# A change to a kernel

A Trainium2 kernel in raw Bass. Each change is traced through the code before it is run; then its result is given, and at the end why.

## The inputs

From the reference program:

~~~python
D_MODEL = 2048
BATCH = 1
SEQ = 256
DEPTH = 2
CTX_LEN = 256
GRID_W = 64
N_EVEN = (DEPTH + 1) // 2
N_ODD = DEPTH // 2
ADA_CHUNKS = 6
NORM_EPS = 1e-6
A_WIDTH = D_MODEL // 2
A_HEAD_DIM = 64
A_HEADS = A_WIDTH // (2 * A_HEAD_DIM)
ROPE_BASE = 10000.0
Q_BLOCK = 128
B_WIDTH = D_MODEL - A_WIDTH
B_HEAD_DIM = 64
B_HEADS = B_WIDTH // B_HEAD_DIM
DECAY_LORA = 64
ICLR_LORA = 64
GATE_LORA = 160
GN_EPS = 64e-5
B_COLS = 3 * B_WIDTH + 2 * DECAY_LORA + 2 * ICLR_LORA + GATE_LORA
IN_COLS = 3 * A_WIDTH + B_COLS
CONV_WIDTH = 31
CONV_CH = D_MODEL
D_FF = 4 * D_MODEL
kernel_name = 'hybrid_diffattn_rwkv7_conformer_dit'
~~~

The reference program's inputs, by name, type and shape:

~~~text
x: float32 [1, 256, 2048]
c: float32 [1, 2048]
ctx: float32 [1, 256, 2048]
c_ctx: float32 [2048]
ada_w: float32 [2, 2048, 12288]
ada_b: float32 [2, 12288]
norm1_g: float32 [2, 2048]
norm2_g: float32 [2, 2048]
mlp_w1: float32 [2, 2048, 8192]
mlp_w2: float32 [2, 8192, 2048]
mix_in_w: float32 [1, 2048, 6560]
mix_out_w: float32 [1, 2048, 2048]
q_norm_g: float32 [1, 64]
k_norm_g: float32 [1, 64]
lambda_q1: float32 [1, 64]
lambda_k1: float32 [1, 64]
lambda_q2: float32 [1, 64]
lambda_k2: float32 [1, 64]
subln_g: float32 [1, 128]
shift_mu: float32 [1, 3488]
decay_w0: float32 [1, 2, 1024]
decay_up: float32 [1, 2, 64, 1024]
iclr_a0: float32 [1, 2, 1024]
iclr_up: float32 [1, 2, 64, 1024]
gate_up: float32 [1, 160, 1024]
k_k: float32 [1, 1024]
k_a: float32 [1, 1024]
r_k: float32 [1, 16, 64]
gn_w: float32 [1, 1024]
gn_b: float32 [1, 1024]
conv_pw1_w: float32 [1, 2048, 4096]
conv_pw1_b: float32 [1, 4096]
conv_dw_w: float32 [1, 31, 2048]
conv_dw_b: float32 [1, 2048]
conv_ln_g: float32 [1, 2048]
conv_ln_b: float32 [1, 2048]
conv_pw2_w: float32 [1, 2048, 2048]
conv_pw2_b: float32 [1, 2048]
~~~

## The kernel

This version passes the check below. Parts that the changes do not touch are left out, as marked.

~~~python
from contextlib import ExitStack
import itertools
import numpy as np
import concourse.bass as bass
from concourse import mybir
ALU = mybir.AluOpType
ACT = mybir.ActivationFunctionType
F32 = mybir.dt.float32
F32R = mybir.dt.float32r
AX_X = mybir.AxisListType.X
P = 128
D = 2048
KT = D // P
# ... lines 14 to 16 left out
NB = 512
CHUNK = 4
NCH = KT // CHUNK
AW = 1024
HEADS = 8
HD = 64
# ... lines 23 to 34 left out
LEVELS = 6
# ... lines 36 to 80 left out
        self.eng.wait_ge(self.sem, self.base + self.n)
    def link(self, ins):
        self.inc(ins)
        self.wait()
    def enter(self, i, per):
        self.start, self.per = self.base + self.n, per
        self.base, self.n = i * per + self.start, 0
    def leave(self, trips):
        assert self.n == self.per, ("steps per iteration", self.n)
        self.base, self.n = self.start + trips * self.per, 0
def rows_of(v):
    return v.rearrange("(j p) -> j p", p=P)
P0 = dict(n1g0=0, n1g1=16, n2g0=32, n2g1=48, dwb=64, lng=80, lnb=96)
P0_ROWS = 112
P1 = dict(pw1b=0, mu=32, a0=60, kk=76, ka=84, rk=92, gnw=100, gnb=108)
P1_ROWS = 116
(C_MR, C_MK, C_MV, C_A0, C_A1, C_KK, C_KA, C_RK, C_GW, C_GB) = range(10)
C_HR, C_OR, C_OKA = 10, 13, 16
C_N = 17
# ... lines 100 to 110 stand in the diff
    def __init__(self, reg, off):
        self.reg, self.off = reg, off
    def n(self, per, c=0):
        return self.reg * per + (self.off * per + c)
    def ds(self, n, first=0):
        return bass.ds(self.reg * n + (self.off * n + first), n)
    def next(self):
        return Pass(self.reg, self.off + 1)
    def last(self):
        return Pass(self.reg, self.off - 1)
def rwkv_memory(nc):
    t = {}
    with ExitStack() as s:
        def sb(name, *shape, dt=F32):
            t[name] = s.enter_context(nc.sbuf_tensor("rw_" + name, list(shape), dt))
        sb("smask", P, 2, 4 * P)
        sb("lmask", P, LEVELS, 2, HB)
        sb("tri", P, 2, P + 1)
        sb("blk", P, P)
# ... lines 130 to 190 left out
def build_trunk(nc, a, out):
    with ExitStack() as top:
# ... lines 193 to 201 left out
        raw = sb(top, "raw", [P, NCH, CHUNK, NB])
# ... lines 203 to 230 left out
        with ExitStack() as s:
            split_hi = sb(s, "split_hi", [P, NCH, CHUNK, NB], F32R)
            split_lo = sb(s, "split_lo", [P, NCH, CHUNK, NB], F32R)
# ... lines 234 to 250 left out
            with ExitStack() as t:
                gpad = sb(t, "gpad", [P, KT, SEQ + 2 * PADW])
                cu = sb(t, "cu", [P, KT, SEQ])
        rw, at = rwkv_memory(nc)
        stage = hbuf[:, 0, :].rearrange("p (b n) -> p b n", n=NB)
        turn = hbuf[:, 1, 0:2 * NB].rearrange("p (s n) -> p s n", n=NB)
        table = lambda n: hbuf[:, 1, 2 * NB + n * P:2 * NB + (n + 1) * P].rearrange("p (t d) -> p t d", d=HD)
        cos_k, sin_k, cos_q, sin_q = table(0), table(1), table(2), table(3)
        gain_k, gain_q = table(4)[:, 0, :], table(4)[:, 1, :]
        head_k = hbuf[:, 1, 0:4 * P].rearrange("p (t n) -> p t n", n=P)
        head_q = hbuf[:, 1, 4 * P:6 * P].rearrange("p (t n) -> p t n", n=P)
        lq = hbuf[:, 1, 2 * NB + 5 * P:2 * NB + 7 * P].rearrange("p (i d) -> p i d", d=HD)
        turn_ss, turn_std = hbuf[:, 1, 4 * NB - P:4 * NB - P + 16], hbuf[:, 1, 4 * NB - P + 16:4 * NB - P + 32]
        sub, lam = hbuf[:, 1, 4 * NB - P + 32:4 * NB - P + 33], hbuf[:, 1, 4 * NB - P + 40:4 * NB - P + 48]
        raw_in = [sem(f"raw_in{c}") for c in range(NCH)]
        hi_done, lo_done = sem("hi_done"), sem("lo_done")
        pe_chunk = sem("pe_chunk")
        pe_ada = sem("pe_ada")
        ada_part = sem("ada_part")
        ada_st = sem("ada_st")
# ... lines 271 to 277 stand in the diff
        COLS = P0_ROWS + P1_ROWS + 2 * 96
        cst_in, cv_in, rows_in, x_in = sem("cst_in"), sem("cv_in"), sem("rows_in"), sem("x_in")
        init_done, sig_done, s_ready = sem("init_done"), sem("sig_done"), sem("s_ready")
        pt_ps, pt_ok = sem("pt_ps"), sem("pt_ok")
        xt_ok = sem("xt_ok")
        ADA_ORDER = [0, 4, 1, 5, 2, 6, 3, 7]
        mt_ps, cols_ok = sem("mt_ps"), sem("cols_ok")
        norm_std, norm_xn, tr_ps, tr_ts, tr_hi, tr_lo = (sem(n) for n in ("norm_std", "norm_xn", "tr_ps", "tr_ts", "tr_hi", "tr_lo"))
        norm_sq, norm_sum = sem("norm_sq"), sem("norm_sum")
        mix_ev_a, mix_ev_d = sem("mix_ev_a"), sem("mix_ev_d")
        mix_st = [sem(f"mix_st{b}") for b in range(4)]
        dve_s, act_s = sem("dve_steps"), sem("act_steps")
        bar = sem("stage_end")
        gate_in = sem("gate_in")
        out_done = sem("out_done")
        pool_go = sem("pool_go")
        w = {"in": a["mix_in_w"][0], "out": a["mix_out_w"][0], "pw1": a["conv_pw1_w"][0], "pw2": a["conv_pw2_w"][0]}
        def ada_src(layer, col):
            return a["ada_w"][layer].rearrange("(p k) n -> p k n", k=KT)[:, :, bass.ds(col, NB)]
        def weight_src(mat, col, n=NB, row=0):
            return mat[bass.ds(row, D), bass.ds(col, n)].rearrange("(k p) n -> p k n", p=P)
        def send(sp, src, n, before, between=None):
            for c in range(NCH):
                if before is not None:
                    kind, i = before
                    if kind == "product":
                        sp.wait_ge(hi_done, i * 4 + (c + 1))
                        sp.wait_ge(lo_done, i * 4 + (c + 1))
                    else:
                        sp.wait_ge(pe_ada, i * 4 + (c + 1))
                sp.dma_start(raw[:, c, :, 0:n], src[:, c * CHUNK:(c + 1) * CHUNK, :]).then_inc(raw_in[c], 16)
                if between:
                    between(c)
        def send_ada(sp, layer, col, before):
            send(sp, ada_src(layer, col), NB, before)
        def pe_ada_chunk(pe, q, b, c, acc, evicted=None):
            if c == 0 and evicted is not None:
                pe.wait_ge(ada_part, evicted)
            pe.wait_ge(raw_in[c], b * 16 + 16)
            for kk in range(CHUNK):
                mm = pe.matmul(ps[32 * kk:32 * kk + 32, ADA_ACC[acc], :], s32[:, c * CHUNK + kk, :], raw[:, c, kk, :],
                               start=(c == 0), stop=(c == NCH - 1))
            mm.then_inc(pe_ada, 1)
# ... lines 321 to 328 left out
        def act_ada(act, layer, col, q, slot, stored, acc):
            act.wait_ge(pe_ada, q * 4 + 4)
            act.wait_ge(ada_st, stored)
            nc.scalar.activation(part[:, slot, :], ps[:, ADA_ACC[acc], :], ACT.Copy).then_inc(ada_part, 1)
            act.wait_ge(ada_part, q + 1)
            act.dma_start(mod_d[layer, :, bass.ds(col, NB)], part[0:P:32, slot, :]).then_inc(ada_st, 16)
        def act_split(act, m, b, n=NB, behind=None, chunks=range(NCH)):
            for c in chunks:
# ... lines 337 to 339 left out
                nc.scalar.activation(split_hi[:, c, :, 0:n], raw[:, c, :, 0:n], ACT.Copy).then_inc(hi_done, 1)
                if behind:
                    behind(c)
        def dve_split(dve, m, chunks=range(NCH), n=NB):
            for c in chunks:
                dve_split_chunk(dve, m, c, n)
        def dve_split_chunk(dve, m, c, n=NB):
            dve.wait_ge(hi_done, m * 4 + (c + 1))
            nc.vector.tensor_tensor(split_lo[:, c, :, 0:n], raw[:, c, :, 0:n], split_hi[:, c, :, 0:n],
                                    ALU.subtract).then_inc(lo_done, 1)
        def pe_product(pe, m, groups, before_chunk=None, bank_free=None):
            for c in range(NCH):
                if before_chunk:
                    before_chunk(c)
                pe.wait_ge(hi_done, m * 4 + (c + 1))
                pe.wait_ge(lo_done, m * 4 + (c + 1))
# ... lines 356 to 370 left out
        def pe_joined(pe, m, base, before_chunk=None, bank_free=None):
            for c in range(NCH):
                if before_chunk:
                    before_chunk(c)
                pe.wait_ge(hi_done, m * 4 + (c + 1))
                pe.wait_ge(lo_done, m * 4 + (c + 1))
# ... lines 377 to 387 left out
        def pe_transposes(pe, n0, src, tiles):
            per = NB // (tiles * P)
            for i in range(KT // per):
# ... lines 391 to 393 left out
                for j in range(per):
                    for t in range(tiles):
                        k = i * per + j
                        o = (j * tiles + t) * P
                        tr = pe.transpose(ps[:, n % 4, o:o + P], src[:, t, k * P:(k + 1) * P], ident[:, :])
# ... lines 399 to 444 left out
        def act_first_split(act, c):
            act.wait_ge(raw_in[c], ADA_A * 16 + 16)
            act.wait_ge(norm_xn, 1)
            nc.scalar.activation(split_hi[:, c, :, :], raw[:, c, :, :], ACT.Copy).then_inc(hi_done, 1)
        HELD = range(NCH - 1)
# ... lines 450 to 515 left out
            steps.link(nc.vector.reciprocal(small[:, 8:8 + tiles], small[:, 4:4 + tiles]))
            for t in range(tiles):
                ins = nc.vector.tensor_scalar(xn[:, t, :], x[:, t, :], small[:, 8 + t:9 + t], None, ALU.mult)
            ins.then_inc(norm_xn, 1)
        def mod_columns(pe, n):
            for m in range(n):
                mm = pe.matmul(ps[:, 6, 32 * m:32 * m + 32], mrow[:, m, :], sel[:, :], start=True, stop=True)
            mm.then_inc(mt_ps, 1)
        def parts_of(layer, chunk):
            return 4 if (layer, chunk) in PARTED else 1
        def load_mod_rows(pool, m, layer, chunk):
            for o in range(2):
                for g in range(parts_of(layer, chunk + o)):
                    r0, col = 32 * g + 16 * o, (chunk + o) * D
                    pool.dma_start(mrow[r0:r0 + 16, m, :], rows_of(mod_d[layer, g, col:col + D])).then_inc(rows_in, 16)
        GATES = [(0, 2), (0, 5), (1, 2), (1, 5)]
        GATE_END = [sum(16 + 16 * parts_of(*x) for x in GATES[:n + 1]) for n in range(4)] + [0]
        def gate_bias(pool, l, c):
            pool.dma_start(gate[:, :], a["ada_b"][l:l + 1, c * D:(c + 1) * D].to_broadcast([P, D])).then_inc(gate_in, 16)
# ... lines 535 to 541 stand in the diff
            eng.wait_ge(bar, 4 * n)
        def mix_bank(m, lane):
            return lane + 4 * (m % 2)
        def mix_out(m):
            if m < 6:
                tts = [2, 3] if m < 2 else [0, 1, 2, 3]
                banks = [0, 2] if m < 2 else [0, 1, 2, 3]
                return [(b, qkv_d[t * P:(t + 1) * P, m * NB:(m + 1) * NB], P, 0) for b, t in zip(banks, tts)]
            res = []
            for j in range(4):
                r0 = (m - 6) * NB + j * P
                rows = min(P, B_COLS - r0)
                t0 = SEQ if m < 8 or r0 >= GL0 else 0
                res.append((j, rwkv_d[r0:r0 + rows, t0:TOK], rows, t0))
            return res
        def mix_groups(m):
            g = []
            for b, dst, rows, t0 in mix_out(m):
                if m < 6:
                    t = (2 + b // 2) if m < 2 else b
                    g.append((False, (0, NB), lambda k, t=t: mx_hi[:, k, t * P:(t + 1) * P],
                              lambda k, t=t: mx_lo[:, k, t * P:(t + 1) * P], ps[:, mix_bank(m, b), :], True))
                else:
                    g.append((True, (b * P, (b + 1) * P), lambda k, t0=t0: mx_hi[:, k, t0:TOK],
                              lambda k, t0=t0: mx_lo[:, k, t0:TOK], ps[:, mix_bank(m, b), 0:TOK - t0], True))
            return g
        def evacuated(m, bank):
# ... lines 569 to 582 stand in the diff
                M_STEPS.append(min(M_STEPS[-1] + STEP_RATE[m], ADA_M * KT))
# ... lines 584 to 590 stand in the diff
        def load_piece(sp, n):
            b, k = divmod(n, KT)
            layer, col = mix_ada(b)
            if n >= M_BUF:
                sp.wait_ge(macc_ok, n - M_BUF + 1)
            sp.dma_start(piece[n % M_BUF], ada_src(layer, col)[:, k, :]).then_inc(piece_in[n % M_BUF], 16)
        def piece_step(dve, n):
            b, k = divmod(n, KT)
            acc, scale = macc[b % 3], s32[:, k, 0:1]
            dve.wait_ge(piece_in[n % M_BUF], 16 * (n // M_BUF + 1))
            if k == 0:
                if b >= 3:
                    dve.wait_ge(mrow_ps, b - 2)
                nc.vector.tensor_scalar(acc, piece[n % M_BUF], scale, None, ALU.mult).then_inc(macc_ok, 1)
            else:
                dve.wait_ge(macc_ok, n)
                nc.vector.scalar_tensor_tensor(out=acc, in0=piece[n % M_BUF], scalar=scale, in1=acc,
                                               op0=ALU.mult, op1=ALU.add).then_inc(macc_ok, 1)
# ... lines 609 to 615 stand in the diff
            act.wait_ge(mrow_ps, b + 1)
            act.wait_ge(mrow_st, 16 * b)
            nc.scalar.activation(mline, ps[:, mix_bank(m + 1, c - 1), 0:P], ACT.Copy).then_inc(mrow_ok, 1)
            act.wait_ge(mrow_ok, b + 1)
            store_rows(act, layer, col, mline).then_inc(mrow_st, 16)
        def stored(m, bank):
            return sum(1 for n in range(m + 1) for b, *_ in mix_out(n) if b == bank)
        def stage_free(m, bank):
            if m <= 4:
                return turn_st, 32 * sum(1 for t in TURNS if t[0] < m)
            return mix_st[bank], 16 * (stored(m, bank) - stored(3, bank) - 1)
        at_cst, at_lam = sem("at_cst"), sem("at_lam")
        at_qk_in, at_v_in = sem("at_qk_in"), sem("at_v_in")
        at_sq, at_ss, at_std, at_rp = sem("at_sq"), sem("at_ss"), sem("at_std"), sem("at_rp")
        turn_st, at_head_in = sem("turn_st"), sem("at_head_in")
        at_tp, at_kT, at_qT = (sem(n) for n in ("at_tp", "at_kT", "at_qT"))
        at_sc, at_mx, at_e, at_p, at_pt, at_pT_a, at_pT_d = (sem(n) for n in ("at_sc", "at_mx", "at_e", "at_p", "at_pt", "at_pT_a", "at_pT_d"))
        at_o, at_std2, at_on, at_ot, at_y = (sem(n) for n in ("at_o", "at_std2", "at_on", "at_ot", "at_y"))
        SC_BANKS = [2, 3, 6, 7]
# ... lines 635 to 641 left out
        def turn_squares(act, n):
            m, (b0, b1) = TURNS[n]
            act.wait_ge(mix_ev_a if b0 < 2 else mix_ev_d, evacuated(m, b0))
            act.wait_ge(mix_ev_a if b1 < 2 else mix_ev_d, evacuated(m, b1))
# ... lines 646 to 740 left out
        def rwkv_pool(pool, first):
            R = rw["rkv"]
            def load_inputs(x):
                pool.wait_ge(rws["v"], x.n(1, 1))
                pool.wait_ge(rws["z_ps"], x.n(2, 2))
                pool.wait_ge(rws["a_ps"], x.n(2, 2))
                pool.sem_inc(pool_go, 1)
                for j, r0 in ((1, AW), (2, 2 * AW)):
                    pool.dma_start(R[:, j, :, 1:SEQ + 1], rwkv_d[x.ds(P, r0), :].rearrange("p (s t) -> p s t", s=2)).then_inc(rws["in"], 16)
                pool.dma_start(R[:, 0, 1, 1:SEQ + 1], rwkv_d[x.ds(P), SEQ:TOK]).then_inc(rws["in"], 16)
                pool.dma_start(rw["wup"][0:HD, :, :], a["decay_up"][0].rearrange("d r n -> r d n")[:, :, x.ds(P)]).then_inc(rws["in"], 16)
                pool.dma_start(rw["aup"][:, :], a["iclr_up"][0].rearrange("d r n -> (d r) n")[:, x.ds(P)]).then_inc(rws["in"], 16)
                pool.dma_start(rw["wup"][HD:HD + 1, :, :], a["decay_w0"][:, :, x.ds(P)]).then_inc(rws["in"], 16)
            def load_gate_up(x):
                pool.wait_ge(rws["g_ps"], x.n(1, 1))
                pool.sem_inc(pool_go, 1)
                pool.dma_start(rw["gup"][:, 0, :], a["gate_up"][0, 0:P, x.ds(P)]).then_inc(rws["gin"], 16)
                pool.dma_start(rw["gup"][0:32, 1, :], a["gate_up"][0, P:GATE, x.ds(P)]).then_inc(rws["gin"], 16)
            if first:
                load_inputs(Pass(0, 0))
                return
            stage_end(pool, 2)
            with pool.Fori(0, HEADS - 1) as i:
# ... lines 764 to 770 stand in the diff
            for j, r0 in enumerate((WL0, AL0)):
                act.dma_start(lora_in[:, j, :, 1:SEQ + 1], rwkv_d[r0:r0 + P, :].rearrange("p (s t) -> p s t", s=2)).then_inc(rws["lora"], 16)
            act.dma_start(gate_rows[:, 0, 1:SEQ + 1], rwkv_d[GL0:GL0 + P, SEQ:TOK]).then_inc(rws["lora"], 16)
            act.dma_start(gate_rows[0:32, 1, 1:SEQ + 1], rwkv_d[GL0 + P:GL0 + GATE, SEQ:TOK]).then_inc(rws["lora"], 16)
        def act_lora_squash(act):
            W = rws
            act.wait_ge(W["init"], 1)
            nc.scalar.activation(rw["th"][:, 0, :], rw["t12"][:, 0, :], ACT.Tanh).then_inc(W["cst2"], 1)
            act.wait_ge(W["cst2"], 1)
            act.dma_start(rw["th"][0:HD, 1, :], rw["th"][HD:P, 0, :]).then_inc(W["th"], 16)
            act.wait_ge(W["init"], 2)
            nc.scalar.activation(rw["sg"][:, 0, :], rw["t12"][:, 1, 0:SEQ], ACT.Sigmoid).then_inc(W["cst2"], 1)
            nc.scalar.activation(rw["sg"][0:32, 1, :], rw["t12"][0:32, 1, SEQ:TOK], ACT.Sigmoid).then_inc(W["cst2"], 1)
        def act_constant_loads(act):
            for n in ("tri", "blk", "smask", "lmask"):
                t = rw[n]
                dst = t[:, :] if n == "blk" else (t[:, :, :, :] if n == "lmask" else t[:, :, :])
                src = a[n]
                if n == "smask" or n == "tri":
                    src = src.rearrange("p (d n) -> p d n", d=2)
                if n == "lmask":
                    src = src.rearrange("p (l d n) -> p l d n", l=LEVELS, d=2)
                act.dma_start(dst, src).then_inc(rws["cst"], 16)
        def rwkv_act(act, steps, attention):
# ... lines 795 to 810 left out
            def exponentials(x, ns):
                for n in ns:
                    d, pr = n // 2, n % 2
                    act.wait_ge(W["cum_ps"], x.n(4, n + 1))
                    src = ps[:, prep_bank(x, 5 + n), 0:2 * (P + 1)].rearrange("p (t s) -> p t s", t=2)
                    nc.scalar.activation(rw["ep"][:, d, 2 * pr:2 * pr + 2, :], src, ACT.Exp, scale=-C_DECAY)
                    nc.scalar.activation(rw["en"][:, d, 2 * pr:2 * pr + 2, :], src, ACT.Exp, scale=C_DECAY).then_inc(W["cum"], 1)
# ... lines 818 to 937 left out
        def dve_lora(dve, steps, part):
# ... lines 939 to 942 left out
            def shift(dst, src, tmp, half_mu, one_mu):
                steps.link(V.tensor_tensor(tmp, src[..., 0:SEQ], src[..., 2:SEQ + 2], ALU.add))
                steps.link(V.tensor_scalar(tmp, tmp, half_mu, None, ALU.mult))
                return V.scalar_tensor_tensor(out=dst, in0=src[..., 1:SEQ + 1], scalar=one_mu, in1=tmp, op0=ALU.mult, op1=ALU.add)
# ... lines 947 to 963 left out
        def rwkv_dve(dve, steps, attention):
# ... lines 965 to 977 left out
            def shift_sum(dst, src):
                steps.inc(V.tensor_tensor(dst, src[..., 0:SEQ], src[..., 2:SEQ + 2], ALU.add))
# ... lines 980 to 982 left out
            def shift_mix(dst, src, tmp, n):
                steps.wait()
                return V.scalar_tensor_tensor(out=dst, in0=src[..., 1:SEQ + 1], scalar=cur[:, C_OR + n:C_OR + n + 1], in1=tmp,
# ... lines 986 to 1167 left out
            def scan(x, last):
                for c in range(4):
# ... lines 1170 to 1177 left out
                    src = ps[:, 3, 0:2 * HD].rearrange("p (d s) -> p d s", d=2)
                    new, old = sp[:, c % 2, :, :], sp[:, 1 - c % 2, :, :]
                    if c:
                        steps.link(V.tensor_tensor(new, src, old, ALU.add))
                        src = new
                    for d in range(2):
                        ins = V.tensor_scalar(new[:, d, :], src[:, d, :], rw["pm"][:, d, c, 0:1], None, ALU.mult)
# ... lines 1185 to 1242 left out
        def rwkv_pe(pe, attention):
            W = rws
            R = rw
# ... lines 1246 to 1272 left out
            def turn(x, n):
# ... lines 1274 to 1279 left out
                d, src = (n - 1) // 2, R["kh"] if n % 2 else R["bh"]
                for t in range(4):
                    tile = R["v"][:, t * P:(t + 1) * P] if n == 0 else src[:, d, t, :]
# ... lines 1283 to 1523 left out
        M_OUT, M_MLP0 = MIX_M, MIX_M + 4
# ... lines 1525 to 1527 left out
        B_OFF = Q_ALL
# ... lines 1529 to 1540 left out
        MROW_LOADS = sum(parts_of(l, c + o) for l, c in ((0, 3), (1, 0)) for o in range(2))
# ... lines 1542 to 1551 left out
        for t in range(NCH * 32):
            L_STEPS.append(min(L_STEPS[-1] + (2, 2, 2, 1, 3, 2, 3, 2)[t // 16 % 2 * 4 + t % NCH], ADA_L * KT))
        L_SUM = {}
        for b in range(ADA_L):
            f = next(t for t in range(NCH * 32) if L_STEPS[t + 1] >= (b + 1) * KT)
            L_SUM[-(-(f + 1) // NCH)] = b
# ... lines 1558 to 1563 left out
        def late_step(dve, n):
# ... lines 1565 to 1567 left out
            if k == 0:
                if b >= 2:
                    dve.wait_ge(mrow_ps, ADA_M + b - 1)
# ... lines 1571 to 1575 left out
        def late_sum(pe, m, b):
            i, k = divmod(m, 8)
            pe.wait_ge(macc_ok, MIX_STEPS + (b + 1) * KT)
            if k == 0:
                pe.wait_ge(res_ps, 4 * i + 3)
                pe.wait_ge(tr_ts, TR0 + 8)
            elif k < 6:
                pe.wait_ge(sum_ok, 4 * i + min(k, 4))
            else:
                pe.wait_ge(res_ps, 4 * i + 5)
            if b:
                pe.wait_ge(mrow_ok, ADA_M + b)
            pe_partition_sums(pe, L_BANK[k], lacc[:, b % 2, :]).then_inc(mrow_ps, 1)
        def late_rows(act, m, b):
            act.wait_ge(mrow_ps, ADA_M + b + 1)
            if b:
                act.wait_ge(mrow_st, 16 * (ADA_M + b))
            nc.scalar.activation(lrow, ps[:, L_BANK[m % 8], 0:P], ACT.Copy).then_inc(mrow_ok, 1)
            act.wait_ge(mrow_ok, ADA_M + b + 1)
            store_rows(act, 1, 2 * D + b * NB, lrow).then_inc(mrow_st, 16)
# ... lines 1596 to 1602 stand in the diff
                        m = 8 * i + k
                        s_w = weight_src(a["mlp_w1"][l], i * D + k * NB) if k < 4 else weight_src(a["mlp_w2"][l], (k - 4) * NB, NB, i * D)
                        send(sp, s_w, NB, src(m0 + m))
            mlp(0, M_MLP0)
            for n in range(8):
                send(sp, weight_src(w["pw1"], n // 2 * NB + n % 2 * D), NB, src(M_PW1 + n))
            for n in range(4):
                send(sp, weight_src(w["pw2"], n * NB), NB, src(M_PW2 + n))
            mlp(1, M_MLP1)
            for k in range(4):
                sp.wait_ge(res_add, 36 + k + 1)
                sp.dma_start(out[0, :, k * NB:(k + 1) * NB].rearrange("(t p) n -> p t n", p=P), hbuf[:, :, k * NB:(k + 1) * NB]).then_inc(out_done, 16)
# ... lines 1615 to 1621 stand in the diff
            pool.dma_start(hbuf[:, :, :], a["x"][0].rearrange("(t p) d -> p t d", p=P)).then_inc(rest_in, 16)
            pool.wait_ge(mrow_zero, 1)
            load_mod_rows(pool, 0, 0, 3)
            load_mod_rows(pool, 1, 1, 0)
            for j, (n, (l, c)) in enumerate(((4, (0, 5)), (20, (1, 2)), (24, (1, 5)))):
                pool.wait_ge(res_add, n)
                if n == 4:
                    pool.wait_ge(mt_ps, 1)
                    for b in range(L_BUF):
                        load_late(pool, b)
                if n == 20:
                    pool.wait_ge(mrow_st, 16 * (ADA_M + ADA_L))
                gate_bias(pool, l, c)
                for g in range(parts_of(l, c)):
                    gate_part(pool, j + 1, l, c, g)
                if n == 4:
                    for b in range(L_BUF, ADA_L * KT):
                        load_late(pool, b)
                if n == 20:
# ... lines 1641 to 1645 left out
        def act_rest(act, steps):
# ... lines 1647 to 1651 left out
            act_split(act, M_OUT, M_OUT + B_OFF, NB, lambda c: rows_high(c + 1))
            for e in range(4):
                act_split(act, M_OUT + e + 1, M_OUT + e + 1 + B_OFF, chunks=HELD if e == 3 else range(NCH))
                if e:
                    act_squares(act, steps, e - 1, e)
            def norm(q, tr0, m):
                act_squares(act, steps, 3, (4, 20, 24)[q - 1])
                act_deviation(act, steps, q)
                act_split(act, m, m + B_OFF, chunks=[NCH - 1])
                act_high(act, tr0, 2, lambda i: xa_hi[:, 2 * i:2 * i + 2, :])
            def mlp_quarter(i, m0, abase, rbase, last, squares=False):
                for k in range(8):
                    m = i * 8 + (m0 + k)
                    if not (last and k == 7):
                        act_split(act, m + 1, m + (1 + B_OFF), NB,
                                  (lambda c, r=8 * i + k: late_rows(act, r, L_SUM[r]) if c == 2 and r in L_SUM else None) if squares else None,
                                  HELD if squares and (i, k) == (Q4 - 1, 7) else range(NCH))
# ... lines 1669 to 1683 left out
            for n in range(8):
# ... lines 1685 to 1689 left out
                for j in range(4):
                    src = ps[:, 4 + 2 * (n % 2) + j // 2, (j % 2) * SEQ:(j % 2 + 1) * SEQ]
                    bias = col_of("pw1b", (n % 2) * KT + 4 * b + j)
                    if n % 2 == 0:
                        ins = nc.scalar.activation(quad(tmpa[:, :, :])[:, j, :], src, ACT.Identity, bias=bias)
                    else:
                        ins = nc.scalar.activation(gpad[:, 4 * b + j, PADW:PADW + SEQ], src, ACT.Sigmoid, bias=bias)
# ... lines 1697 to 1716 left out
            for n in range(4):
                act_split(act, M_PW2 + n + 1, M_PW2 + n + 1 + B_OFF, chunks=HELD if n == 3 else range(NCH))
# ... lines 1719 to 1723 left out
        def dve_rest(dve, steps):
# ... lines 1725 to 1740 left out
            for c in range(4):
# ... lines 1742 to 1744 left out
                dve_split_chunk(dve, M_OUT, c)
# ... lines 1746 to 1756 left out
            def norm(q, tr0, o, m):
                if q == 2:
                    dve.wait_ge(mrow_st, 16 * (ADA_M + ADA_L))
                dve_rdiag(dve, q, steps)
                dve_split_chunk(dve, m, NCH - 1)
# ... lines 1762 to 1766 left out
            def mlp_quarter(i, m0, abase, rbase, last):
                for k in range(8):
                    m = i * 8 + (m0 + k)
                    if not (last and k == 7):
                        for c in HELD if m0 == M_MLP0 and (i, k) == (Q4 - 1, 7) else range(NCH):
# ... lines 1772 to 1794 left out
            for e in range(4):
                dve_split(dve, M_OUT + e + 1, HELD if e == 3 else range(NCH))
                residual(M_OUT + e, e)
# ... lines 1798 to 1832 left out
            for n in range(8):
                if n >= 2 and n % 2 == 0:
                    gate_block(n // 2 - 1)
                for c in range(NCH):
# ... lines 1837 to 1870 left out
            for n in range(4):
                dve_split(dve, M_PW2 + n + 1, HELD if n == 3 else range(NCH))
# ... lines 1873 to 1879 left out
        def pe_rest(pe):
# ... lines 1881 to 1884 left out
            for e in range(4):
# ... lines 1886 to 1889 left out
                pe_product(pe, M_OUT + e, token_groups(e % 2, xa_hi, xa_lo), ready,
# ... lines 1891 to 1903 left out
            def mlp(m0, abase, rbase, tr0):
                for i in range(Q4):
                    for k in range(8):
                        r = 8 * i + k
                        def rows_kept(r=r):
                            if m0 == M_MLP0 and sum(1 for x in L_SUM if x < r):
                                pe.wait_ge(mrow_ok, ADA_M + sum(1 for x in L_SUM if x < r))
# ... lines 1911 to 1935 left out
            pe.wait_ge(mrow_ok, ADA_M + ADA_L)
# ... lines 1937 to 1989 left out
        def _(sp):
            sp.dma_start(cvec[:, 0, :], a["c"].rearrange("a (p k) -> p (a k)", k=KT)).then_inc(cv_in, 16)
            sp.dma_start(cvec[:, 1, :], a["c_ctx"].rearrange("(p k) -> p k", k=KT)).then_inc(cv_in, 16)
            sp.dma_start(ident[:, :], a["ident"]).then_inc(cst_in, 16)
            sp.dma_start(sel[:, :], a["sel"]).then_inc(cst_in, 16)
            sp.dma_start(x4[:, 0:2, :], a["ctx"][0].rearrange("(t p) d -> p t d", p=P)).then_inc(x_in, 16)
            sp.dma_start(x4[:, 2:4, :], a["x"][0].rearrange("(t p) d -> p t d", p=P)).then_inc(x_in, 16)
            for q in range(ADA_A):
                send_ada(sp, 0, ADA_ORDER[q] * NB, ("ada", q - 1) if q else None)
            for m in range(MIX_M):
                n = min(NB, IN_COLS - m * NB)
                def pieces(c, m=m):
                    if m == 1 and c == 0:
                        sp.wait_ge(tr_lo, 16)
                        sp.wait_ge(col_ps, ADA_A)
                        sp.wait_ge(pt_ok, 1)
                        for k in range(M_BUF):
                            load_piece(sp, k)
                    elif m > 1:
                        t = 4 * (m - 2) + c
                        for k in range(M_STEPS[t] + M_BUF, min(M_STEPS[t + 1] + M_BUF, ADA_M * KT)):
                            load_piece(sp, k)
# ... lines 2012 to 2022 stand in the diff
            pool.wait_ge(init_done, 1)
            rows = [(0, "n1g0", a["norm1_g"][0]), (0, "n1g1", a["norm1_g"][1]), (0, "n2g0", a["norm2_g"][0]),
                    (0, "n2g1", a["norm2_g"][1]), (0, "dwb", a["conv_dw_b"][0]), (0, "lng", a["conv_ln_g"][0]),
                    (0, "lnb", a["conv_ln_b"][0]), (1, "pw1b", a["conv_pw1_b"][0]),
                    (1, "mu", a["shift_mu"][0, 0:27 * P]), (1, "a0", a["iclr_a0"][0].rearrange("d n -> (d n)")),
                    (1, "kk", a["k_k"][0]), (1, "ka", a["k_a"][0]), (1, "rk", a["r_k"][0].rearrange("h n -> (h n)")),
                    (1, "gnw", a["gn_w"][0]), (1, "gnb", a["gn_b"][0])]
            for t, name, v in rows:
                r0 = (P0 if t == 0 else P1)[name]
                pool.dma_start(prow[t][r0:r0 + v.shape[0] // P, :], rows_of(v)).then_inc(rows_in, 16)
            pool.dma_start(prow[1][P1["mu"] + 27:P1["mu"] + 28, 0:32], a["shift_mu"][0:1, 27 * P:B_COLS]).then_inc(rows_in, 16)
            pool.dma_start(dwr, a["conv_dw_w"][0]).then_inc(rows_in, 16)
            for l in range(2):
                pool.dma_start(brow[l][0:96, :], rows_of(a["ada_b"][l])).then_inc(rows_in, 16)
            for src, dst in ((a["cos"], cos_k), (a["sin"], sin_k)):
                pool.dma_start(dst, src.rearrange("p (a n) -> p a n", a=4)[:, 0:2, 0:HD]).then_inc(at_cst, 16)
            pool.dma_start(gain_k, a["k_norm_g"].to_broadcast([P, HD])).then_inc(at_cst, 16)
            pool.dma_start(gain_q, a["q_norm_g"].to_broadcast([P, HD])).then_inc(at_cst, 16)
            for i, n in enumerate(("lambda_q1", "lambda_k1", "lambda_q2", "lambda_k2")):
# ... lines 2042 to 2052 left out
            for b in range(4):
                pool.wait_ge(mix_st[b], 16 * (stored(MIX_M - 1, b) - stored(3, b)))
# ... lines 2055 to 2066 left out
        def _(act):
# ... lines 2068 to 2073 left out
            for q in range(ADA_A):
# ... lines 2075 to 2097 left out
            for m in range(MIX_M):
                if m + 1 < MIX_M:
                    act_split(act, m + 1, ADA_A + m + 1, min(NB, IN_COLS - (m + 1) * NB), lambda c, m=m: rows_at(m, c))
                else:
                    for c in range(NCH):
                        rows_at(m, c)
                act.wait_ge(pe_chunk, 4 * m + 4)
                for b, dst, r, t0 in mix_out(m):
                    if b < 2:
# ... lines 2107 to 2109 left out
                        nc.scalar.activation(stage[:, b, 0:n], ps[:, mix_bank(m, b), 0:n], ACT.Copy).then_inc(mix_ev_a, 1)
                for b, dst, r, t0 in mix_out(m) if m >= 4 else []:
                    act.wait_ge(mix_ev_a if b < 2 else mix_ev_d, evacuated(m, b))
# ... lines 2113 to 2147 left out
            def attention(first_rates, first_decays, first_exponentials):
                keys(0)
                for n in range(HEADS + 1):
                    if n < HEADS:
                        exponentials(n, (0, 1, 2))
                    if n:
                        first_turned(n - 1)
                    if n == HEADS:
                        first_decays()
                    if n < HEADS:
                        exponentials(n, (3,))
                    if n:
                        squares(n - 1)
                    if n + 1 < HEADS:
                        keys(n + 1)
                    if n:
                        root(n - 1)
                    if n == 5:
                        act_lora_squash(act)
                    elif n == 3:
# ... lines 2168 to 2175 stand in the diff
            act_rest(act, steps)
        @block.vector
        def _(dve):
            steps = Steps(dve, dve_s)
            steps.inc(nc.vector.memset(s32[:, :, :], 0.0))
            steps.inc(nc.vector.memset(ones[:, :], 1.0))
            steps.inc(nc.vector.memset(epsc[:, 0:1], NORM_EPS))
            steps.inc(nc.vector.memset(epsc[:, 1:2], GN_EPS))
            steps.link(nc.vector.memset(hbuf[:, 0, 0:4 * P], 0.0))
            nc.vector.memset(small[:, :], 0.0).then_inc(init_done, 1)
            dve.wait_ge(sig_done, 1)
            dve.wait_ge(cv_in, 32)
            for i in range(2):
                nc.vector.tensor_tensor(s32[:, :, i], cvec[:, i, :], cvec[:, 2 + i, :], ALU.mult).then_inc(s_ready, 1)
            dve.wait_ge(s_ready, 2)
            steps.inc(nc.vector.tensor_tensor(cvec[:, 3, :], cvec[:, 0, :], cvec[:, 2, :], ALU.mult))
            dve_scale(dve, 0, steps, x4, xn4, 4)
            dve.wait_ge(pt_ps, 1)
            steps.inc(nc.vector.tensor_copy(pcol[:, 0, 0:P0_ROWS], ps[:, 6, 0:P0_ROWS]))
# ... lines 2195 to 2212 left out
            for m in range(MIX_M):
                for c in range(NCH):
                    if m + 1 < MIX_M:
# ... lines 2216 to 2230 left out
                for b, dst, r, t0 in mix_out(m):
                    if b >= 2:
# ... lines 2233 to 2235 left out
                        nc.vector.tensor_copy(stage[:, b, 0:n], ps[:, mix_bank(m, b), 0:n]).then_inc(mix_ev_d, 1)
# ... lines 2237 to 2311 left out
        def _(pe):
# ... lines 2313 to 2315 left out
            for q in range(ADA_A):
                for c in range(NCH):
                    pe_ada_chunk(pe, q, q, c, q % 2, q - 1 if q >= 2 else None)
# ... lines 2319 to 2334 left out
            pe_ada_columns(pe, ADA_A - 1)
            for m in range(MIX_M):
                gs = mix_groups(m)
                banks = [b for b, *_ in mix_out(m)]
                def bank_free(g, m=m, banks=banks):
# ... lines 2340 to 2343 left out
                    elif m == 1:
                        pe.wait_ge(ada_part, ADA_A)
                        pe.wait_ge(tr_ts, 16)
                    elif m > 1:
                        b = banks[g]
                        last = max((n for n in range(m - 2, -1, -2) if any(x[0] == b for x in mix_out(n))), default=None)
                        if last is not None:
                            pe.wait_ge(mix_ev_a if b < 2 else mix_ev_d, evacuated(last, b))
# ... lines 2352 to 2363 left out
                elif i < 4:
                    pe.wait_ge(at_qk_in, 32)
                else:
                    pe.wait_ge(at_head_in, 80)
                k, q = (head_k, head_q) if i == 0 else (A["k"][:, :, i * P:(i + 1) * P], A["q"][:, :, i * P:(i + 1) * P])
                if i >= 2:
                    pe.wait_ge(at_pT_a, i - 1)
                    pe.wait_ge(at_pT_d, i - 1)
                for t in range(4):
                    tr = pe.transpose(ps[:, 0, t * P:(t + 1) * P], k[:, t, :], ident[:, :])
                tr.then_inc(at_tp, 1)
                for t in range(2):
                    tr = pe.transpose(ps[:, 1, t * P:(t + 1) * P], q[:, t, :], ident[:, :])
                tr.then_inc(at_tp, 1)
            def scores(i):
                pe.wait_ge(at_kT, i + 1)
                pe.wait_ge(at_qT, i + 1)
                if i:
                    pe.wait_ge(at_e, i * 4)
# ... lines 2383 to 2390 stand in the diff
                    for k in range(4):
                        tr = pe.transpose(ps[:, k // 2, (k % 2) * SEQ + t * P:(k % 2) * SEQ + (t + 1) * P],
                                          A["p"][:, t, k * P:(k + 1) * P], ident[:, :])
                tr.then_inc(at_pt, 1)
            def values(i):
                pe.wait_ge(at_pT_a, i + 1)
                pe.wait_ge(at_pT_d, i + 1)
                pe.wait_ge(at_v_in, 16)
                if i:
                    pe.wait_ge(at_y, i)
                for t in range(2):
                    for k in range(4):
                        mm = pe.matmul(ps[:, 5, t * P:(t + 1) * P], A["pT"][:, k, t * P:(t + 1) * P], A["v"][:, k, i * P:(i + 1) * P],
                                       start=(k == 0), stop=(k == 3))
                mm.then_inc(at_o, 1)
            def outputs_turned(i):
                pe.wait_ge(at_on, i + 1)
                for t in range(2):
                    tr = pe.transpose(ps[:, 5, SEQ + t * P:SEQ + (t + 1) * P], A["on"][:, t, :], ident[:, :])
                tr.then_inc(at_ot, 1)
            def attention(first_rates, first_decays, first_norm):
                turned(0)
                for n in range(HEADS + 1):
                    if n < HEADS:
# ... lines 2415 to 2435 stand in the diff
                outputs_turned(HEADS - 1)
            rwkv_pe(pe, attention)
            pe_rest(pe)
_INS = ['x', 'c', 'ctx', 'c_ctx', 'ada_w', 'ada_b', 'norm1_g', 'norm2_g', 'mlp_w1', 'mlp_w2', 'mix_in_w', 'mix_out_w',
        'q_norm_g', 'k_norm_g', 'lambda_q1', 'lambda_k1', 'lambda_q2', 'lambda_k2', 'subln_g', 'shift_mu',
        'decay_w0', 'decay_up', 'iclr_a0', 'iclr_up', 'gate_up', 'k_k', 'k_a', 'r_k', 'gn_w', 'gn_b',
        'conv_pw1_w', 'conv_pw1_b', 'conv_dw_w', 'conv_dw_b', 'conv_ln_g', 'conv_ln_b', 'conv_pw2_w', 'conv_pw2_b']
def kernel(**inputs):
    import concourse.bacc as _bacc
    from concourse.bass_utils import run_bass_kernel_spmd as _run
    nc = _bacc.Bacc("TRN2", target_bir_lowering=False, num_devices=1)
    arrays, aps = {}, {}
    for name, v in [(n, inputs[n]) for n in _INS] + list(shape_constants().items()):
        v = np.ascontiguousarray(v)
        arrays[f"in_{name}_dram"] = v
        aps[name] = nc.dram_tensor(f"in_{name}_dram", v.shape, mybir.dt.from_np(v.dtype), kind="ExternalInput").ap()
    out = nc.dram_tensor("out_0_dram", (1, SEQ, D), F32, kind="ExternalOutput").ap()
    build_trunk(nc, aps, out)
    r = _run(nc, [arrays], core_ids=[0])
    return r.results[0]["out_0_dram"]
~~~

## The check

Each version is built for the chip and then run in the instruction-level simulator with its race detector on. The run must end, and the outputs must be finite and agree with the reference within bounds. A version can fail by a data race, a semaphore race, a deadlock, NaN or inf, wrong values, a read of memory that it has not written, or a refusal by the build. The simulator fills memory that was never written with NaN and refuses most reads of bytes that still belong to an earlier tile.

## Change 1, to the kernel above

~~~diff
--- before.py
+++ after.py
@@ -100,11 +100,11 @@
 PE_F = 5
 DIAG_SLOTS = 6
 MIX_M = 13
-ADA_A, ADA_T = 8, 1
-ADA_M, M_BUF = 16, 6
+ADA_A, ADA_T = 8, 0
+ADA_M, M_BUF = 24, 6
 ADA_L, L_BUF = 16, 3
 Q_AT = ADA_A
-Q_ALL = Q_AT + ADA_T * HEADS
+Q_ALL = Q_AT + ADA_T
 SCAN = [[0, 1, 2, 3], [1, 0, 3, 2]]
 RW_DVE = 36
 class Pass:
@@ -271,7 +271,7 @@
         col_ps = sem("col_ps")
         piece_in = [sem(f"piece_in{b}") for b in range(M_BUF)]
         mrow_zero = sem("mrow_zero")
-        PARTED = [(0, 2), (0, 3)]
+        PARTED = []
         late_in = [sem(f"late_in{b}") for b in range(L_BUF)]
         MIX_STEPS = ADA_M * KT
         macc_ok, mrow_ps, mrow_ok, mrow_st = sem("macc_ok"), sem("mrow_ps"), sem("mrow_ok"), sem("mrow_st")
@@ -535,7 +535,7 @@
         def gate_part(pool, n, l, c, g):
             pool.wait_ge(gate_in, GATE_END[n - 1] + (g + 1) * 16)
             if n == 0:
-                pool.wait_ge(ada_st, 16 * 4)
+                pool.wait_ge(mrow_st, 16 * ADA_M)
             pool.dma_start(gate[:, :], mod_d[l, g:g + 1, c * D:(c + 1) * D].to_broadcast([P, D]), accum_op=ALU.add).then_inc(gate_in, 16)
         def stage_end(eng, n):
             eng.drain().then_inc(bar, 1)
@@ -569,14 +569,16 @@
             mine = 0 if bank < 2 else 2
             return sum(1 for n in range(m + 1) for b, *_ in mix_out(n) if mine <= b < mine + 2 and (n < m or b <= bank))
         def mix_ada(b):
-            return (0, (16 + b) * NB) if b < 8 else (1, (b - 8) * NB)
+            if b < 8:
+                return 0, (16 + b) * NB
+            return (1, (b - 8) * NB) if b < 16 else (0, (b - 8) * NB)
         def pe_partition_sums(pe, bank, acc):
             for g in range(4):
                 mm = pe.matmul(ps[32 * g:32 * g + 32, bank, 0:P], ones[:, 0:32], acc[:, g * P:(g + 1) * P], start=True, stop=True)
             return mm
         def store_rows(act, layer, col, rows):
             return act.dma_start(mod_d[layer, 0, col:col + NB].rearrange("(g n) -> g n", g=4), rows[0:P:32, :])
-        STEP_RATE = [3, 1, 7, 4, 4, 8, 3, 3, 7, 7, 7, 8, 8]
+        STEP_RATE = [3, 2, 8, 7, 7, 9, 10, 10, 11, 11, 12, 12, 0]
         M_STEPS = [0]
         for m in range(MIX_M):
             for c in range(NCH):
@@ -584,7 +586,7 @@
         M_SUM = {}
         for b in range(ADA_M):
             t = next(j for j in range(len(M_STEPS)) if M_STEPS[j] >= (b + 1) * KT) + 1
-            while t % NCH not in (1, 2) or t in M_SUM:
+            while t % NCH == 0 or t in M_SUM:
                 t += 1
             M_SUM[t] = b
         M_INSIDE = M_SUM
@@ -609,7 +611,7 @@
         def sum_rows(pe, m, c, b):
             pe.wait_ge(macc_ok, (b + 1) * KT)
             if m >= 1:
-                pe.wait_ge(mix_ev_a, evacuated(m - 1, c - 1))
+                pe.wait_ge(mix_ev_a if c < 3 else mix_ev_d, evacuated(m - 1, c - 1))
             pe_partition_sums(pe, mix_bank(m + 1, c - 1), macc[b % 3]).then_inc(mrow_ps, 1)
         def keep_rows(act, m, c, b):
             layer, col = mix_ada(b)
@@ -764,7 +766,7 @@
                 load_inputs(Pass(i, 1))
                 load_gate_up(Pass(i, 0))
             gate_bias(pool, 0, 2)
-            for g in range(4):
+            for g in range(parts_of(0, 2)):
                 gate_part(pool, 0, 0, 2, g)
             load_gate_up(Pass(0, HEADS - 1))
         def act_lora_loads(act):
@@ -1596,7 +1598,7 @@
         def sync_rest(sp):
             src = lambda m: ("product", m - 1)
             for e in range(4):
-                send(sp, weight_src(w["out"], e * NB), NB, src(M_OUT + e) if e else ("ada", Q_ALL - 1))
+                send(sp, weight_src(w["out"], e * NB), NB, src(M_OUT + e))
             def mlp(l, m0):
                 for i in range(Q4):
                     for k in range(8):
@@ -1615,7 +1617,6 @@
             sp.wait_ge(out_done, 64)
         def pool_rest(pool):
             stage_end(pool, 3)
-            pool.wait_ge(ada_st, 16 * HEADS)
             pool.wait_ge(mrow_st, 16 * ADA_M)
             pool.wait_ge(ysp_hi, 4)
             pool.wait_ge(ysp_lo, 4)
@@ -2012,11 +2013,6 @@
                 send(sp, weight_src(w["in"], m * NB, n), n, ("product", m - 1) if m else ("ada", ADA_A - 1), pieces)
             for k in range(M_STEPS[4 * (MIX_M - 2)] + M_BUF, ADA_M * KT):
                 load_piece(sp, k)
-            sp.wait_ge(hi_done, 4 * MIX_M)
-            sp.wait_ge(lo_done, 4 * MIX_M)
-            with sp.Fori(0, HEADS) as i:
-                q = i + Q_AT
-                send_ada(sp, 0, i * NB + Q_AT * NB, ("ada", q - 1))
             sync_rest(sp)
         @block.gpsimd
         def _(pool):
@@ -2168,8 +2164,6 @@
                         act_constant_loads(act)
                     if n == HEADS:
                         first_exponentials()
-                    if n < HEADS:
-                        act_ada(act, 0, (n + Q_AT) * NB, n + Q_AT, 0, n * 16, 0)
                     if n == HEADS - 1:
                         first_rates()
             rwkv_act(act, steps, attention)
@@ -2383,8 +2377,6 @@
                 for n, (h, t) in enumerate([(0, 0), (0, 1), (1, 0), (1, 1)]):
                     pe.matmul(ps[:, SC_BANKS[n], :], A["qT"][h * HD:(h + 1) * HD, t * P:(t + 1) * P],
                               A["kT"][h * HD:(h + 1) * HD, :], start=True, stop=True).then_inc(at_sc, 1)
-            def weights(i, c):
-                pe_ada_chunk(pe, i + Q_AT, i + (Q_AT + MIX_M), c, 0, i + Q_AT)
             def maps_turned(i):
                 for t in range(2):
                     pe.wait_ge(at_p, i * 2 + (t + 1))
@@ -2415,21 +2407,14 @@
                         scores(n)
                     if n >= 2:
                         outputs_turned(n - 2)
-                    if n < HEADS:
-                        weights(n, 0)
-                        weights(n, 1)
                     if n:
                         maps_turned(n - 1)
-                    if n < HEADS:
-                        weights(n, 2)
                     if n == HEADS:
                         first_decays()
                     if n:
                         values(n - 1)
                     if n + 1 < HEADS:
                         turned(n + 1)
-                    if n < HEADS:
-                        weights(n, 3)
                     if n == HEADS - 1:
                         first_rates()
                 first_norm()
~~~

### Trace

**Step 1, the hunks in order.**
- Constants: ADA_T 1→0, ADA_M 16→24, Q_ALL 16→8.
- PARTED: (0,2) and (0,3) drop to one part.
- gate_part n=0: the wait moves from `ada_st` 64 to `mrow_st` 384.
- mix_ada: b=16..23 get layer 0, columns (b-8)*NB. STEP_RATE is new.
- M_SUM may use c=3. sum_rows then waits `mix_ev_d`, bank lane 2.
- The pool's gate loop follows parts_of.
- sync_rest: the first send waits on product 12.
- pool_rest loses `ada_st` 128. The SP loop of 8 ada sends goes.
- act_ada and the four PE weights calls leave attention.

**Step 2, columns.** b=16 gives 8*512 = 4096 = 2*D; b=23 gives 15*512. So chunks 2 and 3 of layer 0 are filled. b=0..7 give chunks 4 and 5, b=8..15 layer 1 chunks 0 and 1. The removed calls wrote `(n + Q_AT) * NB`, n=0..7, the same columns. `store_rows` writes part 0 only, after `ones` has summed all partitions, and one part is now read. The scale `s32[:, k, 0:1]` suits the row layout `(p k)`. The values agree.

**Step 3, step totals.** M_STEPS at m boundaries: 12, 20, 52, 80, 108, 144, 184, 224, 268, 312, 360, then 372, 384, 384, 384 in m=11. The total 24*16 = 384 is reached at index 46. SP's tail loads 366..383, joining the loop's last end, M_STEPS[44]+6 = 366. No piece is skipped.

**Step 4, M_SUM by hand.** Slots t for b=0..23: 7, 11, 13, 15, 17, 21, 22, 25, 26, 27, 29, 30, 33, 34, 35, 37, 38, 39, 41, 42, 43, 45, 46, 47. All are distinct, increasing and below 52. Thus `mrow_ps`, `mrow_ok` and `mrow_st` still count b in order.

At DVE slot t=(m,c) with rate 12 and m=10, pieces past the sixth come from SP after weight chunk (m+2,c), which needs `hi_done` and `lo_done` for (m+1,c); for m=11 they come from SP's tail. The DVE order is left out (2216-2230), but the former rate 8 also exceeded 6 in a passing kernel, so the split must come before the seventh step. Each load then waits `macc_ok` n-5, which the step six places earlier meets. Twelve works as eight did.

**Step 6, accumulator reuse.** `dve.wait_ge(mrow_ps, b - 2)` needs the sum of b-3.
- First: b=3 starts in slot 11, sum 0 is in slot 7.
- Middle: b=10 starts at step 160, slot 25, and sum 7 is also slot 25, (6,1). PE needs product 6 chunk 0, whose splits DVE made in m=5, and ACT's eviction of product 5; neither depends on the waiting step.
- b=15 and slot 33, b=16 and slot 34, b=18 and slot 37 are alike: same m, so the DVE evictions of m-1 are already issued.
- Last: b=23 starts in slot 44, sum 20 is slot 43.

No cycle is visible.

**Step 7, does PE wait too early for a sum?** A sum in slot t needs M_STEPS[t-1] or less, completed by DVE slot t-2. For c=3 that is (m,1), needing split (m+1,1), hence product m chunk 1, which is before chunk 3. For t=47, steps 372..383 are DVE slot 45. ACT's row copy at (m,1) waits on a sum PE issues before chunk 3. No circle from these lines, assuming the left-out placement in the product follows (m,c).

**Step 8, the c=3 bank.** t=7 is (1,3), bank mix_bank(2,2)=2. Product 0 used banks 0 and 2; evacuated(0,2)=1 on `mix_ev_d`, whose only increment up to then is that eviction. t=11: bank 6, evacuated(1,2)=2, which is product 1's lane 2. t=47: bank 2, previous user product 10, evicted by DVE. The conditional wait names the right counter.

**Step 9, can product m+1 overwrite before keep_rows has read?** The printed part of bank_free waits only for the older eviction. The old slots 1 and 2 had the same need, since ACT reads them after split (m+1,1) or (m+1,2) while product m+1 may start after split (m+1,0). So a `mrow_ok` wait must be in the left-out 2340-2343. Whether it covers lane 2 cannot be read. The late version, `rows_kept`, counts all sums. This stays a risk without a printed fault. If the wait covers c=3, ACT reaches it after split (m+1,3), which needs a weight chunk already allowed by `lo_done` (m,3).

**Step 10, `mline`.** keep_rows waits `mrow_st` 16*b before writing and `mrow_ok` b+1 before the DMA. The Trainium skill's DMA page says only the full 16 means the data landed; serial stores keep 384 exact, so `16 * ADA_M` in both pool waits covers every mod row.

**Step 11, raw counts.** Sends before M_OUT: 8+13 = 21. `act_split(act, M_OUT, M_OUT + B_OFF` has 13+8 = 21. It matches. The first out send waits `hi_done` and `lo_done` 48+c+1, exactly the two readers of raw for product 12. Raw was occupied by ada weights through attention before, so early filling takes no shared space.

**Step 12, removed waits.** From PE: `ada_part` i+8 and `raw_in`. From ACT: `pe_ada`, `ada_st` and `ada_part`. Scores still wait `at_e`, values `at_pT_*` and `at_y`, turned `at_pT_*`, outputs_turned `at_on`. Printed attention PSUM banks 0-3, 5-7 keep these explicit waits. The ada accumulator bank loses its user. first_rates and first_decays are left out.

**Step 13, gate and rows.** GATE_END becomes 32, 64, 96, 128. n=0: bias 16, then one accumulate waits 0+16 and ends at 32. MROW_LOADS follows parts_of. mrow rows 32..47, 64..79 and 96..111 for (0,3) are no longer loaded. Chunk 4's rows 48, 80, 112 were never loaded before yet entered the `mod_columns` matmul, so the `mrow_zero` clear had to reach them. A full clear is the natural reading, though its line is left out.

**Step 14, late part.** `ADA_M + b - 1`, `MIX_STEPS` and `ADA_M + ADA_L` all move with the constant.

**Step 15, weighing.** Counts, columns and buffers close, and no hang appears. The riskiest access is the c=3 sum into lane 2, closed on its write side by `mix_ev_a if c < 3 else mix_ev_d`; its read side rests on an unseen wait. If that wait were narrow, the failure would be a PSUM race. The forecast is that the version passes.

Verdict before the run: it passes the check (chance of passing: 79 in 100).

### Result

The version passed the check. It also gave the right result on a Trainium2 chip.

## Why change 1 passed

A near version deadlocked:

~~~text
DeadlockException: Deadlock detected!
simulate(): machine quiescent with 41 timeline(s) still parked — deadlock:
  core 0 I-1016: parked on SemWait { wait: SyncWait { sync_type: semaphore, id: 121, ant_name: Some("macc_ok"), wait_mode: sem_ge_imm, wait_value: Some(369), wait_reg: None }, receive_overhead_ns: 0 }
  core 0 I-14994: parked on SemWait { wait: SyncWait { sync_type: semaphore, id: 105, ant_name: Some("lo_done"), wait_mode: sem_ge_imm, wait_value: Some(52), wait_reg: None }, receive_overhead_ns: 29 }
~~~

From that version to this one:

~~~diff
--- before.py
+++ after.py
@@ -579,5 +579,5 @@
         def store_rows(act, layer, col, rows):
             return act.dma_start(mod_d[layer, 0, col:col + NB].rearrange("(g n) -> g n", g=4), rows[0:P:32, :])
-        STEP_RATE = [3, 1, 8, 6, 6, 9, 10, 10, 10, 10, 11, 12, 12]
+        STEP_RATE = [3, 2, 8, 7, 7, 9, 10, 10, 11, 11, 12, 12, 0]
         M_STEPS = [0]
         for m in range(MIX_M):
@@ -587,5 +587,5 @@
         for b in range(ADA_M):
             t = next(j for j in range(len(M_STEPS)) if M_STEPS[j] >= (b + 1) * KT) + 1
-            while t % NCH not in (1, 2) or t in M_SUM:
+            while t % NCH == 0 or t in M_SUM:
                 t += 1
             M_SUM[t] = b
@@ -612,5 +612,5 @@
             pe.wait_ge(macc_ok, (b + 1) * KT)
             if m >= 1:
-                pe.wait_ge(mix_ev_a, evacuated(m - 1, c - 1))
+                pe.wait_ge(mix_ev_a if c < 3 else mix_ev_d, evacuated(m - 1, c - 1))
             pe_partition_sums(pe, mix_bank(m + 1, c - 1), macc[b % 3]).then_inc(mrow_ps, 1)
         def keep_rows(act, m, c, b):
~~~

The tightest place is the schedule of 24 row sums over 52 slots (13 products of 4 chunks). `while t % NCH == 0 or t in M_SUM` gives slots 7, 11, 13 up to 45, 46, 47, all inside the loop. Each accumulator reuse, `dve.wait_ge(mrow_ps, b - 2)`, then has a sum that PE can issue first.

The near version used `t % NCH not in (1, 2)`, two slots per product. From its first slot, 9, only 22 slots remain for 24 sums. With its rates the backlog puts sums 18 and 19 at slots 49 and 50, and sums 20 to 23 at 53, 54, 57 and 58, past the last slot, 51. Step 368 starts block 23 in slot 46 and waits for `mrow_ps` 21, which sum 20 would have supplied.

The message fits. `macc_ok` 369 is SP's wait before loading piece 374 (374 - 6 + 1), and step 368 is the one that never completes. `lo_done` 52 is likely PE's wait for product 12, chunk 3, behind the same stuck DVE, which had done chunk 2 (51). DVE's own wait is not among the printed lines. The rule comes from the code: every wait needs a reachable increment.

Opening c = 3 puts sums in lane 2, which DVE evicts, and `mix_ev_a if c < 3 else mix_ev_d` names that engine's counter.

The trace in hindsight. The forecast was right. Steps 4 and 6 decided it: all 24 slots below 52 and each reuse behind a reachable sum; step 8 found the DVE counter for lane 2. The recount of M_STEPS, the slot list, the same-slot cases 25, 33, 34 and 37, and banks 2, 6 and 2 agrees. Steps 5, 7, 9, 12 and 13 rested partly on left-out lines: the order of split and steps, the place of the sum in the product, the `mrow_ok` wait before a bank is reused, the users of the freed bank, and the clearing of `mrow`. The pass shows no race or unwritten read there on the tested schedule; the unseen lines stay unseen.

To carry over. When more work items are packed into a fixed number of loop slots by a rule that skips slots, list every assigned slot and check that the last lies inside the loop and that each buffer reuse waits on an item whose slot can be reached first. When a new slot class is opened, check which engine evicts its PSUM bank and that the wait names that engine's counter.
